# A change to a kernel

A Trainium2 kernel in raw Bass. Each change is traced through the code before it is run; then its result is given, and at the end why.

## The inputs

From the reference program:

~~~python
D_MODEL = 1024
BATCH = 1
SEQ = 512
DEPTH = 2
GLA_HEADS = 4
GLA_DK = 64
GLA_DV = 128
GLA_RANK = 16
GLA_TAU = 16.0
GLA_CHUNK = 64
DIFF_HEADS = 4
DIFF_DH = 64
DIFF_DV = 2 * DIFF_DH
Q_BLOCK = 128
A_QK = GLA_HEADS * GLA_DK
A_V = GLA_HEADS * GLA_DV
B_QK = DIFF_HEADS * 2 * DIFF_DH
B_V = DIFF_HEADS * DIFF_DV
EVEN_IN = 2 * A_QK + 2 * A_V + GLA_RANK + 2 * B_QK + B_V
EVEN_MIX = A_V + B_V
DIL_PATTERNS = ((128, 1), (512, 4), (2048, 16))
DIL_GROUPS = 3
DIL_HEADS = 4
DIL_DH = 128
ODD_IN = DIL_GROUPS * 3 * DIL_HEADS * DIL_DH
ODD_MIX = DIL_HEADS * DIL_DH
D_FF = 2816
CONV_W = 3
EPS = 1e-6
N_EVEN = (DEPTH + 1) // 2
N_ODD = DEPTH // 2
GRID_W = 64
CTX_LEN = 256
HEAD_DIM = 64
ATTN_WIDTH = D_MODEL // 2
N_Q_HEADS = ATTN_WIDTH // HEAD_DIM
N_KV_HEADS = 2
Q_GROUP = N_Q_HEADS // N_KV_HEADS
KV_WIDTH = N_KV_HEADS * HEAD_DIM
ATTN_SCALE = HEAD_DIM ** -0.5
ROPE_THETA = 10000.0
POOL_WINDOWS = (2, 4, 8, 16)
POOL_WIDTH = D_MODEL - ATTN_WIDTH
CHUNK = 128
N_MOD = 9
def setup_inputs(seed=0):
    out = dict(first_inputs(seed))
    for name, value in second_inputs(seed + 1).items():
        if name != "x":
            out[name + "_2"] = value
    return out
def setup_inputs(seed=0):
    import zlib
    import numpy as np
    out = dict(_drawn_inputs(seed))
    spreads = {}
    factors = {'norm_ffn': 2.999,
     'ev_b_a': 2.961,
     'ev_gla_gain': 6.311,
     'ev_dq_gain': 4.566,
     'ev_dk_gain': 4.969,
     'ev_lq1': 6.184,
     'ev_lk1': 8.0,
     'ev_diff_gain': 4.793,
     'od_q_gain': 8.0,
     'od_k_gain': 8.0,
     'ffn_conv_b': 6.192,
     'ctx_2': 8.0,
     'c_ctx_2': 4.253,
     'b_mod_2': 5.589,
     'norm_g_2': 3.245,
     'qk_norm_g_2': 8.0,
     'pool_scale_2': 8.0,
     'v_norm_g_2': 21.575,
     'b_sp_2': 31.081,
     'ev_lq2': 8.0,
     'ev_lk2': 8.0}
    for name, (base, spread) in spreads.items():
        noise = np.random.default_rng([zlib.crc32(name.encode()), seed]).standard_normal(out[name].shape)
        drawn = base * np.exp(spread * noise) if base else spread * noise
        out[name] = __import__('jax').numpy.asarray(drawn.astype(out[name].dtype))
    for name, factor in factors.items():
        out[name] = (out[name] * factor).astype(out[name].dtype)
    return out
~~~

## The kernel

This version passes the check below. Parts that the changes do not touch are left out, as marked.

~~~python
from contextlib import ExitStack
import numpy as np
import concourse.bass as bass
from concourse import mybir
F32 = mybir.dt.float32
F32R = mybir.dt.float32r
U32 = mybir.dt.uint32
ALU = mybir.AluOpType
ACT = mybir.ActivationFunctionType
AX_X = mybir.AxisListType.X
P = 128
D = 1024
DC = D // P
S = 512
TT = S // P
CTX = 256
FF = 2816
FC = FF // P
# ... lines 19 to 71 left out
SPLIT = {}
# ... lines 73 to 77 left out
    SPLIT[_name] = (_n, _k)
# ... lines 79 to 87 left out
NPAR = _n
# ... lines 89 to 94 left out
SM_MAX, SM_SUM = 8, 12
# ... lines 96 to 102 left out
def build(nc, stream, mod_stream, c_rows, params, xT, ctxT, keep, k_even, k_odd, k_a, w_a2, pool_w, w_spT, b_sp, out):
    def ts(i, n):
        return bass.ts(i, n)
    with ExitStack() as es:
# ... lines 107 to 111 left out
        h_hi = sb("h_hi", [P, DC, S], F32R)
# ... lines 113 to 116 left out
        stg = sb("stg", [P, 2, S])
# ... lines 118 to 120 left out
        par = sb("par", [P, NPAR])
# ... lines 122 to 125 left out
        ident_r = sb("ident_r", [P, P], F32R)
        causal_r = sb("causal_r", [P, P], F32R)
        small = sb("small", [P, 64])
        crow = sb("crow", [P, 2, D])
        mraw = sb("mraw", [P, 2, D])
        ident = kp[:, KC_IDENT:KC_IDENT + P]
# ... lines 132 to 147 left out
        stgh = stg[:].rearrange("p b (h n) -> p (b h) n", n=HS)
        (aq, ak, sag, bq, bk, av, bv, arT, wa2, ke, gt, decay, attm, gb, kk, kkT, gst) = scope([
            ("aq", [P, 2, S]), ("ak", [P, 2, S]), ("sag", [P, 4, S]), ("bq", [P, 4, S]), ("bk", [P, 4, S]),
            ("av", [P, TT, S]), ("bv", [P, TT, S]), ("arT", [16, S]), ("wa2", [16, 256]), ("ke", [P, NEVEN]),
            ("gt", [P, 4, S]), ("decay", [P, 2, 8]), ("attm", [P, 2, S]), ("gb", [P, 2, S]), ("kk", [P, 2, S]),
            ("kkT", [P, 2, S]), ("gst", [P, 2, 7, P])])
        _, *dtmp = scope([("below", [P, 24 * S + S + 256 + NEVEN + 4 * S + 16 + 2 * S]),
                          ("dP", [P, 2, 2 * S]), ("dW", [P, 2, S]), ("dWT", [P, 2, S])])
        oq, okk, ov, ko, ko_r, oP, oW, oWT, oo = scope([
            ("oq", [P, 6, S]), ("okk", [P, 6, S]), ("ov", [P, 3, TT, 256]), ("ko", [P, NODD]), ("ko_r", [P, NODD], F32R),
            ("oP", [P, 2, 768]), ("oW", [P, 2, 768]), ("oWT", [P, 2, 768]), ("oo", [P, 4, S])])
# ... lines 159 to 165 stand in the diff
            ("u", [P, 8, S]), ("vt", [P, TT, D]), ("wsp", [P, 8, P]), ("bsp", [P, 8, P]), ("sv", [P, 2, S]),
            ("vss", [P, 16])])
        pairs = [es.enter_context(nc.psum_tensor(f"banks{i}", [P, 2, 512], F32)) for i in range(4)]
        flat = [p_[:].rearrange("p b n -> p (b n)") for p_ in pairs]
        bank = [pairs[i // 2][:, i % 2, :] for i in range(8)]
        acc = [[bank[0], bank[1]], [bank[2], bank[3]]]
        aux = bank[4:8]
# ... lines 173 to 178 left out
        stg_ready = sem("stg_ready")
# ... lines 180 to 209 left out
        def att_sems(n):
            return {k: sem(f"{n}_{k}") for k in ("scores", "negmax", "probs", "weights", "turned", "copied", "mixed",
                                                 "taken")}
        def hn_sems(n):
            return {k: sem(f"{n}_{k}") for k in ("sq", "stat", "rstd", "out")}
        sem_diff, sem_odd, sem_a = att_sems("diff"), att_sems("odd"), att_sems("rope")
# ... lines 216 to 220 left out
            n += k
        gla = {k: sem(f"gla_{k}") for k in ("la", "abs", "b", "eb", "kk", "turned", "copied", "kv", "state", "att",
                                            "masked", "out", "taken", "lastdiff")}
        lam_sem = {k: sem(f"lam_{k}") for k in ("prod", "sum", "exp")}
        rope = {k: sem(f"rope_{k}") for k in ("rot", "done")}
        poolm = {k: sem(f"poolm_{k}") for k in ("diff", "mixed")}
# ... lines 227 to 233 stand in the diff
            r = NORM_ROUND[norm]
            if r is None:
                e.wait_ge(ctx_loaded if norm == "ctx0" else x_loaded[c], 16)
            else:
                e.wait_ge(x_written, written(r, c, first_half))
        def w_hi(s):
# ... lines 240 to 246 left out
        def norm_scale(norm, c):
            if norm in PLAIN:
                return par[:, PLAIN[norm] + c:PLAIN[norm] + c + 1]
# ... lines 250 to 261 left out
        def _(sp):
# ... lines 263 to 279 left out
            sp.wait_ge(stg_ready, SPLIT["conv1"][0] + 1)
# ... lines 281 to 287 left out
        def _(pe):
            mm = nc.tensor.matmul
# ... lines 290 to 306 left out
            def unit_ready(norm, u):
                pe.wait_ge(hi_done, SPLIT[norm][0] + u + 1)
                pe.wait_ge(lo_done, SPLIT[norm][0] + u + 1)
            def stat(norm, k):
# ... lines 311 to 315 left out
                mm(aux[0][:, a:b], mean_of[D], ss[:, a:b], start=True, stop=True).then_inc(stat_done, 1)
# ... lines 317 to 429 left out
            def attention(sems, n0, end, scores, nblocks, w_ap, mix):
                def score(n):
                    if n >= n0 + 2:
                        pe.wait_ge(sems["probs"], n - 1)
                    scores(n, acc[n % 2]).then_inc(sems["scores"], 1)
                def turn(n):
                    pe.wait_ge(sems["weights"], n + 1)
                    if n >= 1:
                        pe.wait_ge(sems["copied"], n)
                    for b in range(nblocks(n)):
                        last = nc.tensor.transpose(aux[b // 4][:, (b % 4) * P:(b % 4) * P + P],
                                                   w_ap[:, n % 2, b * P:(b + 1) * P], ident)
                    last.then_inc(sems["turned"], 1)
                def mixed(n):
                    pe.wait_ge(sems["copied"], n + 1)
                    mix(n).then_inc(sems["mixed"], 1)
                score(n0)
                score(n0 + 1)
                for n in range(n0, end):
                    if n + 2 < end:
                        score(n + 2)
                    turn(n)
                    if n > n0:
                        mixed(n - 1)
                mixed(end - 1)
            def masked(dst, lhsT, rhs, col, mask):
                mm(dst, lhsT, rhs, start=True, stop=False)
                w = mask.shape[1]
                return mm(dst[:, col:col + w], ident_r[:], mask, start=False, stop=True)
# ... lines 459 to 477 left out
            for p in range(2):
# ... lines 479 to 481 left out
                last.then_inc(gla["turned"], 1)
            pe.wait_ge(gla["copied"], 2)
# ... lines 484 to 493 left out
            def gla_att(hd):
                p, b = hd // 2, 64 * (hd % 2)
                if hd >= 2:
                    pe.wait_ge(gla["masked"], hd - 1)
                for t in range(TT):
                    tk = slice(t * P, (t + 1) * P)
                    last = mm(aux[hd % 2][:, tk], ak[b:b + 64, p, tk], aq[b:b + 64, p, tk], start=True, stop=True)
# ... lines 501 to 503 left out
            for hd in range(4):
# ... lines 505 to 507 left out
                pe.wait_ge(gla["masked"], hd + 1)
                if hd >= 2:
                    pe.wait_ge(gla["taken"], hd - 1)
                o = aux[2 + hd % 2]
                for t in range(TT):
                    tk = slice(t * P, (t + 1) * P)
                    last = mm(o[:, tk], av[:, t, hd * P:(hd + 1) * P], attm[:, hd % 2, tk], start=True, stop=False,
                              skip_group_check=True)
                    for n in (2 * t, 2 * t + 1):
                        if n:
                            last = mm(o[:, 64 * n:64 * n + 64], gst[b:b + 64, p, n - 1, :],
                                      aq[b:b + 64, p, 64 * n:64 * n + 64], start=False, stop=True,
                                      skip_group_check=True)
                last.then_inc(gla["out"], 1)
            head_stats("gla", range(4), 128)
            pe.wait_ge(lam_sem["prod"], 1)
            mm(aux[2][:, 0:2], ones, small[:, 0:2], start=True, stop=True).then_inc(lam_sem["sum"], 1)
            pe.wait_ge(hn["out"], HN["qk"][0] + 8)
# ... lines 526 to 533 stand in the diff
                if t == 0 and hd >= 2:
                    pe.wait_ge(sem_diff["taken"], hd - 1)
                for b in range(t + 1):
                    last = mm(aux[2 + hd % 2][:, t * P:(t + 1) * P], bv[:, b, hd * P:(hd + 1) * P],
                              dtmp[2][:, n % 2, b * P:(b + 1) * P], start=(b == 0), stop=(b == t))
                return last
            pe.wait_ge(masks_ready, 2)
            attention(sem_diff, 0, 16, diff_scores, lambda n: DIFF_U[n][1] + 1, dtmp[1], diff_mix)
            head_stats("diff", range(4), 128)
            halved("cffn0", h_hi, h_lo, DC, SPLIT["even"][0])
            ffn("conv0", S, lead=2)
            last_halved("conv0", "mix1")
            for ps in range(2):
                s = slab_of(f"odd_in{ps}")
                for i in range(6):
                    if ps or i >= 2:
                        slab_out(s + i, (s + i) % 2, h_hi, h_lo, DC, S)
                    if i:
                        head_stats(f"odd{ps}", [2 * i - 2, 2 * i - 1], 128)
                for g in range(3):
                    cls = [slice(t * P, (t + 1) * P) if g == 0 else slice(t, S, 4) for t in range(4)]
# ... lines 555 to 559 left out
                def odd_scores(n, dst):
                    hh, r = ODD_U[n % 8]
                    masked(dst[0], oq[:, hh, r:S:4], okk[:, hh, :], 0, ko_r[:, KO_NEAR + r * S:KO_NEAR + (r + 1) * S])
# ... lines 563 to 566 left out
                def odd_mix(n):
                    hh, r = ODD_U[n % 8]
                    if r == 0 and n // 4 >= 2:
                        pe.wait_ge(sem_odd["taken"], n // 4 - 1)
# ... lines 571 to 576 left out
                attention(sem_odd, 8 * ps, 8 * ps + 8, odd_scores, lambda n: 6, oW, odd_mix)
# ... lines 578 to 604 left out
            def rotate(i):
# ... lines 606 to 608 left out
                src = qa[:, i, :] if i < 4 else kall[:, CTX:]
                mm(aux[2 + i % 2][:], ka[:, KA_ROT:KA_ROT + P], src, start=True, stop=True).then_inc(rope["rot"], 1)
# ... lines 611 to 613 left out
            slab_out(s + 3, (s + 3) % 2, h_hi, h_lo, DC, S)
# ... lines 615 to 617 left out
            slab_out(s + 4, (s + 4) % 2, h_hi, h_lo, DC, S)
# ... lines 619 to 622 left out
            for kc in range(DC):
                pe.wait_ge(hc_hi_done, kc + 1)
                pe.wait_ge(hc_lo_done, kc + 1)
                three(acc[slot][0][:, 0:CTX], w_tile(whi, slot, kc, 0), w_tile(wlo, slot, kc, 0), hc_hi[:, kc, :],
                      hc_lo[:, kc, :], kc == 0, kc == 7)
            for i in range(2):
                o = acc[slot][1][:, P * i:P * i + P]
                for kc in range(DC):
                    a_h, a_l = hc_hi[:, kc, i * P:(i + 1) * P], hc_lo[:, kc, i * P:(i + 1) * P]
                    mm(o, a_h, w_tile(whi, slot, kc, 1), start=(kc == 0), stop=False)
                    mm(o, a_l, w_tile(whi, slot, kc, 1), start=False, stop=False)
                    last = mm(o, a_h, w_tile(wlo, slot, kc, 1), start=False, stop=(kc == 7))
            last.then_inc(slab_done, 1)
            head_stats("ctx", [0], 64, CTX)
# ... lines 637 to 663 stand in the diff
            ffn("ffn10", S, lead=2)
            last_halved("ffn10", "m11")
            s = slab_of("c_in")
            for i in range(2, 6):
                slab_tokens(s + i, (s + i) % 2, toks)
            for i in (6, 7):
                slab_out(s + i, (s + i) % 2, h_hi, h_lo, DC, S)
            pe.wait_ge(cmix["v"], TT)
            pe.wait_ge(stage_loaded, 112)
            for g in range(8):
                if g >= 2:
                    pe.wait_ge(cmix["sv"], g - 1)
                for t in range(TT):
                    last = mm(aux[2 + g % 2][:, t * P:(t + 1) * P], vt[:, t, g * P:(g + 1) * P], wsp[:, g, :],
                              start=True, stop=True)
                last.then_inc(cmix["mixed"], 1)
            halved("m12", h_hi, h_lo, DC, SPLIT["c"][0])
# ... lines 681 to 683 left out
        def _(act):
            step = [0]
            def link(ins):
                step[0] += 1
                ins.then_inc(act_step, 1)
                act.wait_ge(act_step, step[0])
            A = nc.scalar.activation
            def split_next(s, i2=0):
                if s + 2 < NSLAB:
                    act.wait_ge(raw_loaded[s % 2], 16 * ((s + 2) // 2 + 1) + 8 * i2)
                    act.wait_ge(slab_done, s + 1 + i2)
                    A(whi[:, s % 2, :], raw[:, s % 2, :], ACT.Copy).then_inc(whi_done, 1)
            def square(norm, k):
                c, a, b = SUMS[norm][k]
                x_ready(act, norm, c, first_half=(a == 0 and b == HS and norm in HALVED))
                if k == 0:
                    if STAT_AT[norm]:
                        act.wait_ge(stat_done, STAT_AT[norm])
                    dst = ss[:, a:b]
                else:
                    if k >= 3:
                        act.wait_ge(sum_done, SUM_AT[norm] + k - 2)
                    dst = sq[:, k % 2, a:b]
                A(dst, res[TOKENS[norm]][:, c, a:b], ACT.Square).then_inc(sq_ready, 1)
            def split_extra(s):
                act.wait_ge(raw_loaded[s % 2], 16 * (s // 2 + 1))
                A(w_hi(s), raw[:, s % 2, :], ACT.Copy).then_inc(whi_done, 1)
# ... lines 711 to 717 left out
            def inverse(name, k=0):
# ... lines 719 to 723 left out
                inv_rms(aux[0][:, a:b], r, r).then_inc(rstd_ready, 1)
            def unit_hi(norm, u):
                c, a, b = UNITS[norm][u]
                n = SPLIT[norm][0] + u
                act.wait_ge(stg_ready, n + 1)
                shift = norm_shift(norm, c)
                if shift is None:
                    A(h_hi[:, c, a:b], stgh[:, u % 4, :], ACT.Copy).then_inc(hi_done, 1)
                else:
                    A(h_hi[:, c, a:b], stgh[:, u % 4, :], ACT.Identity, bias=shift).then_inc(hi_done, 1)
# ... lines 734 to 761 left out
            def split_hi(n, dst, T=S):
                act.wait_ge(stg_ready, n + 1)
                A(dst, stg[:, n % 2, 0:T], ACT.Copy).then_inc(hi_done, 1)
# ... lines 765 to 768 left out
            def head_inverse(n, T=S):
# ... lines 770 to 773 left out
                inv_rms(aux[n % 2][:, 0:T], r, r).then_inc(hn["rstd"], 1)
# ... lines 775 to 802 left out
            def ffn(name, kind, T, layer, middle=None, early=None, each=None):
                s0, n0 = slab_of(name), SPLIT[name][0]
                def chunk(s, slot, c, i2, n, dst):
# ... lines 806 to 812 left out
                    if kind == "conv":
                        wc = PC["conv_w"] + layer * 3 * 2 * FC
                        bc = PC["conv_b"] + layer * 2 * FC
                        act.wait_ge(stg_ready, n - 1 + i2)
                        A(cg[:, b, 0:T], g, ACT.Identity, scale=par[:, bass.ds(wc + 2 * 2 * FC + c + i2, 1)],
                          bias=par[:, bass.ds(bc + c + i2, 1)]).then_inc(center_done, 1)
                        A(cv[:, b, 0:T], v, ACT.Identity, scale=par[:, bass.ds(wc + 2 * 2 * FC + FC + c + i2, 1)],
                          bias=par[:, bass.ds(bc + FC + c + i2, 1)]).then_inc(center_done, 1)
                    else:
                        act.wait_ge(stg_ready, n - 1 + i2)
# ... lines 823 to 829 left out
                    act.wait_ge(stg_ready, n + 1 + i2)
                    A(dst, stg[:, b, 0:T], ACT.Copy).then_inc(hi_done, 1)
# ... lines 832 to 867 left out
            def attention(sems, n0, end, width, ncomp, scale, p_ap, wt_ap):
                def expo(n):
                    act.wait_ge(sems["negmax"], n + 1)
                    if n >= n0 + 2:
                        act.wait_ge(sems["weights"], n - 1)
                    b = n % 2
                    for c in range(ncomp):
                        w = width(n)
                        last = A(p_ap[:, b, c * S:c * S + w], flat[b][:, c * S:c * S + w], ACT.Exp, scale=scale,
                                 bias=small[:, SM_MAX + 2 * b + c:SM_MAX + 2 * b + c + 1],
                                 accum_out=small[:, SM_SUM + 4 * b + c:SM_SUM + 4 * b + c + 1])
                    last.then_inc(sems["probs"], 1)
                def copy(n):
                    act.wait_ge(sems["turned"], n + 1)
                    if n >= 2:
                        act.wait_ge(sems["mixed"], n - 1)
                    w = width(n)
                    A(wt_ap[:, n % 2, 0:w], flat[2][:, 0:w], ACT.Copy).then_inc(sems["copied"], 1)
                expo(n0)
                for n in range(n0, end):
                    if n + 1 < end:
                        expo(n + 1)
                    copy(n)
# ... lines 891 to 896 left out
            act.dma_start(par[:], params).then_inc(par_loaded, 16)
# ... lines 898 to 901 left out
            for b in range(2):
                act.wait_ge(raw_loaded[b], 16)
                A(whi[:, b, :], raw[:, b, :], ACT.Copy).then_inc(whi_done, 1)
# ... lines 905 to 928 left out
            def gla_pair(p):
# ... lines 930 to 934 left out
                A(kk[:, p, :], gt[:, 1, :], ACT.Ln, bias=ones[:, 0:1]).then_inc(gla["abs"], 1)
# ... lines 936 to 941 left out
                A(gt[:, 3, :], gt[:, 2, :], ACT.Exp, scale=1.0 / 16).then_inc(gla["lastdiff"], 1)
            for i in range(4):
                s = slab_of("even_in", 9 + i)
                act.wait_ge(slab_done, s + 1)
                dst = (av, av, bv, bv)[i]
# ... lines 947 to 954 left out
            for p in range(2):
                act.wait_ge(gla["turned"], p + 1)
                A(kkT[:, p, :], aux[2 + p][:], ACT.Copy).then_inc(gla["copied"], 1)
            head_norm("gla", [gt[:, j, :] for j in range(4)], ready=lambda i: act.wait_ge(gla["taken"], i + 1))
# ... lines 959 to 961 left out
            A(small[:, 2:4], aux[2][:, 0:2], ACT.Exp).then_inc(lam_sem["exp"], 1)
            attention(sem_diff, 0, 16, lambda n: (DIFF_U[n][1] + 1) * P, 2, 0.125, dtmp[0], dtmp[2])
            head_norm("diff", [bq[:, j, :] for j in range(4)], ready=lambda i: act.wait_ge(sem_diff["taken"], i + 1))
# ... lines 965 to 972 left out
            for ps in range(2):
                nm = f"odd_in{ps}"
                if ps:
                    act.wait_ge(sem_odd["mixed"], 8)
# ... lines 977 to 988 left out
                attention(sem_odd, 8 * ps, 8 * ps + 8, lambda n: 768, 1, 128.0 ** -0.5, oP, oWT)
# ... lines 990 to 1010 left out
            def m00_units(k):
                for u in m00_units_at(k):
                    c, a, b = UNITS["m00"][u]
                    act.wait_ge(m00_y, u + 1)
                    A(h_hi[:, c, a:b], stgh[:, 1 + 2 * (u % 2), :], ACT.Identity, bias=norm_shift("m00", c))\
# ... lines 1016 to 1025 left out
            for i in range(2):
                take("a_in", i, qa[:, 2 * i, :])
                head_step("a", 2 * i, slab_of("a_in", i), [qa[:, 2 * i, :], qa[:, 2 * i + 1, :]])
            act.dma_start(wpool[:], pool_w.rearrange("g p n -> p g n")).then_inc(stage_loaded, 16)
            act.wait_ge(ctx_normed, 8)
            for c in range(4):
                A(hc_hi[:, c, :], cx[:, c, :], ACT.Copy).then_inc(hc_hi_done, 1)
            take("a_in", 2, kall[:, CTX:])
            head_step("a", 4, slab_of("a_in", 2), [kall[:, CTX:]])
            for c in range(4, 8):
                A(hc_hi[:, c, :], cx[:, c, :], ACT.Copy).then_inc(hc_hi_done, 1)
            take("a_in", 3, pp[:, 0, 8:8 + S])
            head_inverse(HN["a"][0] + 4)
            take("a_in", 4, pp[:, 2, 8:8 + S])
            act.wait_ge(slab_done, slab_of("ctx_kv") + 1)
            head_square(HN["ctx"][0], acc[slab_of("ctx_kv") % 2][0][:, 0:CTX], CTX)
            take("ctx_kv", 0, kall[:, 0:CTX], w=CTX)
# ... lines 1043 to 1051 stand in the diff
            ffn("ffn10", "swiglu", S, 0)
            halved("m11", ACT.Gelu_apprx_tanh)
            def c_u(i):
                s = slab_of("c_in", i if i < 2 else i + 4)
                act.wait_ge(slab_done, s + 1)
                for j in range(2):
                    A(u[:, 2 * i + j, :], acc[s % 2][j][:], ACT.Gelu_apprx_tanh)
# ... lines 1059 to 1063 left out
            for i in range(4):
                s = slab_of("c_in", 2 + i)
                act.wait_ge(slab_done, s + 1)
                for j in range(2):
                    A(vt[:, 2 * j:2 * j + 2, 256 * i:256 * i + 256],
                      acc[s % 2][j][:].rearrange("p (t n) -> p t n", n=256), ACT.Gelu_apprx_tanh)
# ... lines 1070 to 1072 left out
            for t in range(TT):
                A(sv[:].rearrange("p b n -> p (b n)"), vt[:, t, :], ACT.Square, accum_out=vss[:, t:t + 1])\
                    .then_inc(cmix["ss"], 1)
                act.wait_ge(cmix["ss"], t + 1)
            link(A(vss[:, 4:8], vss[:, 0:4], ACT.Ln, scale=1.0 / D, bias=par[:, PC["eps"]:PC["eps"] + 1]))
            A(vss[:, 8:12], vss[:, 4:8], ACT.Exp, scale=-0.5).then_inc(cmix["rs"], 1)
            act.wait_ge(cmix["rs"], 1)
            for t in range(2):
                A(vt[:, t, :], vt[:, t, :], ACT.Copy, scale=vss[:, 8 + t:9 + t]).then_inc(cmix["v"], 1)
# ... lines 1082 to 1089 left out
        def _(dve):
            V = nc.vector
            step = [0]
            def link(ins):
                step[0] += 1
                ins.then_inc(dve_step, 1)
                dve.wait_ge(dve_step, step[0])
# ... lines 1097 to 1103 left out
            def stg_free(n):
                if n >= 2:
                    dve.wait_ge(hi_done, n - 1)
                    dve.wait_ge(lo_done, n - 1)
# ... lines 1108 to 1117 left out
            def unit_y(norm, u):
# ... lines 1119 to 1126 left out
                V.scalar_tensor_tensor(out=stgh[:, u % 4, :], in0=res[TOKENS[norm]][:, c, a:b], scalar=norm_scale(norm, c),
                                       in1=rstd[:, RSTD_SLOT[norm], a:b], op0=ALU.mult, op1=ALU.mult)\
                    .then_inc(stg_ready, 1)
            def unit_lo(norm, u):
                c, a, b = UNITS[norm][u]
                dve.wait_ge(hi_done, SPLIT[norm][0] + u + 1)
# ... lines 1133 to 1145 left out
            def residual_half(s, r, gate, first_half, order):
# ... lines 1147 to 1151 left out
                for j in range(2):
# ... lines 1153 to 1157 left out
                    if gate is None:
                        ins = V.tensor_tensor(y, ps, y, ALU.add)
                    else:
                        ins = V.scalar_tensor_tensor(out=y, in0=ps, scalar=gates[:, gate, c:c + 1], in1=y, op0=ALU.mult,
# ... lines 1162 to 1198 left out
            def residual(s, r, T, gate):
                i = s[1]
                dve.wait_ge(slab_done, s[0] + i + 1)
                for j in range(2):
# ... lines 1203 to 1206 left out
                    if gate is None:
                        ins = V.tensor_tensor(y[:, c, :], ps, y[:, c, :], ALU.add)
                    else:
                        ins = V.scalar_tensor_tensor(out=y[:, c, :], in0=ps, scalar=gates[:, gate, c:c + 1],
# ... lines 1211 to 1230 left out
            def adapt(norms, halves):
                for n, ly, j, w in norms:
                    k = 72 * ly + 8 * (3 * j + 1)
                    g = par[:, PC["norm_g"] + 24 * ly + 8 * j:PC["norm_g"] + 24 * ly + 8 * j + 8]
                    V.scalar_tensor_tensor(out=modA[:, n, :], in0=modT[:, k:k + 8, w], scalar=1.0, in1=g, op0=ALU.add,
                                           op1=ALU.mult).then_inc(small_ready, 1)
# ... lines 1237 to 1242 left out
            def ffn(name, kind, T, layer, gate, middle=None, early=None, each=None):
                s0, n0 = slab_of(name), SPLIT[name][0]
                def chunk(s, slot, c, i2, n):
                    b = n % 2
                    g, v = acc[slot][0], acc[slot][1]
                    if kind == "conv":
                        wc = PC["conv_w"] + layer * 3 * 2 * FC
                        k0 = CONV_CH[name] + c
                        for h, (buf, ps) in enumerate(((cg, g), (cv, v))):
                            dve.wait_ge(center_done, 2 * k0 + h + 1 + 2 * i2)
                            for tap, sh in ((1, 1), (0, 2)):
                                if sh == 2:
                                    dve.wait_ge(tap_done, 4 * k0 + 2 * h + 1 + 4 * i2)
                                V.scalar_tensor_tensor(
                                    out=buf[:, b, sh:T], in0=ps[:, 0:T - sh],
                                    scalar=par[:, bass.ds(wc + tap * 2 * FC + h * FC + c + i2, 1)],
                                    in1=buf[:, b, sh:T], op0=ALU.mult, op1=ALU.add).then_inc(tap_done, 1)
# ... lines 1260 to 1267 left out
                    V.tensor_tensor(stg[:, b, 0:T], sg[:, b, 0:T], right, ALU.mult).then_inc(stg_ready, 1)
# ... lines 1269 to 1305 left out
            def head_out(name, i, src, gain, dst, T=S):
                n = HN[name][0] + i
                dve.wait_ge(hn["rstd"], n + 1)
                V.scalar_tensor_tensor(out=dst, in0=src, scalar=gain, in1=rstd[:, n % 2, 0:T], op0=ALU.mult,
                                       op1=ALU.mult).then_inc(hn["out"], 1)
# ... lines 1311 to 1313 left out
            def attention(sems, n0, end, ncomp, scale, p_ap, w_ap, nblocks, after):
                def negmax(n):
                    b = n % 2
                    dve.wait_ge(sems["scores"], n + 1)
                    if n >= n0 + 2:
                        dve.wait_ge(sems["probs"], n - 1)
                    if n >= 1:
                        dve.wait_ge(sems["negmax"], n)
                    if ncomp == 2:
                        w = nblocks(n) * P
                        link(V.tensor_reduce(small[:, 40:42], pairs[b][:, :, 0:w], AX_X, ALU.max))
                    else:
                        link(V.tensor_reduce(small[:, 40:41], flat[b][:, 0:768], AX_X, ALU.max))
                    V.tensor_scalar(small[:, SM_MAX + 2 * b:SM_MAX + 2 * b + ncomp], small[:, 40:40 + ncomp], -scale, None,
                                    ALU.mult).then_inc(sems["negmax"], 1)
                def weights(n):
                    b = n % 2
                    dve.wait_ge(sems["probs"], n + 1)
                    if n >= n0 + 2:
                        dve.wait_ge(sems["turned"], n - 1)
                    w = nblocks(n) * P
                    sums = small[:, SM_SUM + 4 * b:SM_SUM + 4 * b + ncomp]
                    if n >= 1:
                        dve.wait_ge(sems["weights"], n)
                    link(V.reciprocal(small[:, 44:44 + ncomp], sums))
                    if ncomp == 2:
                        link(V.tensor_tensor(small[:, 46:47], small[:, 45:46], small[:, 5:6], ALU.mult))
                        link(V.tensor_scalar(w_ap[:, b, 0:w], p_ap[:, b, 0:w], small[:, 44:45], None, ALU.mult))
                        V.scalar_tensor_tensor(out=w_ap[:, b, 0:w], in0=p_ap[:, b, S:S + w], scalar=small[:, 46:47],
                                               in1=w_ap[:, b, 0:w], op0=ALU.mult, op1=ALU.add)\
                            .then_inc(sems["weights"], 1)
                    else:
                        V.tensor_scalar(w_ap[:, b, 0:w], p_ap[:, b, 0:w], small[:, 44:45], None, ALU.mult)\
                            .then_inc(sems["weights"], 1)
                negmax(n0)
                for n in range(n0, end):
                    if n + 1 < end:
                        negmax(n + 1)
                    weights(n)
                    if n >= n0 + 2:
                        after(n - 2)
                after(end - 2)
                after(end - 1)
# ... lines 1357 to 1363 left out
            V.tensor_copy(ident_r[:], ident).then_inc(masks_ready, 1)
            V.tensor_copy(causal_r[:], causal).then_inc(masks_ready, 1)
# ... lines 1366 to 1393 left out
            def gla_pair(p):
# ... lines 1395 to 1407 left out
                V.tensor_tensor(kk[:, p, :], ak[:, p, :], gt[:, 3, :], ALU.mult).then_inc(gla["kk"], 1)
                V.scalar_tensor_tensor(out=aq[:, p, :], in0=aq[:, p, :], scalar=0.125, in1=gt[:, 0, :],
                                       op0=ALU.mult, op1=ALU.mult).then_inc(gla["eb"], 1)
                V.tensor_tensor(ak[:, p, :], ak[:, p, :], gt[:, 1, :], ALU.mult).then_inc(gla["eb"], 1)
            for i in range(4):
                s = slab_of("even_in", 9 + i)
                dve.wait_ge(slab_done, s + 1)
                dst = (av, av, bv, bv)[i]
# ... lines 1416 to 1426 left out
            for n in range(7):
# ... lines 1428 to 1430 left out
                for hd in range(4):
# ... lines 1432 to 1435 left out
                    else:
                        ins = V.scalar_tensor_tensor(out=gst[b:b + 64, p, n, :], in0=gst[b:b + 64, p, n - 1, :],
# ... lines 1438 to 1441 left out
            for hd in range(4):
# ... lines 1443 to 1448 left out
                last.then_inc(gla["masked"], 1)
                if hd >= 1:
                    dve.wait_ge(gla["out"], hd)
                    V.tensor_copy(gt[:, hd - 1, :], aux[2 + (hd - 1) % 2][:]).then_inc(gla["taken"], 1)
            dve.wait_ge(gla["out"], 4)
            V.tensor_copy(gt[:, 3, :], aux[3][:]).then_inc(gla["taken"], 1)
            dve.wait_ge(gla["taken"], 4)
# ... lines 1456 to 1459 left out
            for j in range(4):
                stg_free(n0 + j)
                V.tensor_tensor(stg[:, (n0 + j) % 2, :], gt[:, j, :], sag[:, j, :], ALU.mult).then_inc(stg_ready, 1)
# ... lines 1463 to 1465 left out
            def diff_after(n):
                hd, t = DIFF_U[n]
                if t == TT - 1:
                    dve.wait_ge(sem_diff["mixed"], n + 1)
                    V.tensor_copy(bq[:, hd, :], aux[2 + hd % 2][:]).then_inc(sem_diff["taken"], 1)
            attention(sem_diff, 0, 16, 2, 0.125, dtmp[0], dtmp[1], lambda n: DIFF_U[n][1] + 1, diff_after)
            dve.wait_ge(sem_diff["taken"], 4)
# ... lines 1473 to 1476 left out
            for j in range(4):
                free(j)
                V.tensor_copy(stg[:, (n0 + 4 + j) % 2, :], bq[:, j, :]).then_inc(stg_ready, 1)
# ... lines 1480 to 1482 left out
            for ps in range(2):
                nm = f"odd_in{ps}"
                if ps:
                    dve.wait_ge(sem_odd["mixed"], 8)
# ... lines 1487 to 1505 left out
                def odd_after(n):
                    hh, r = ODD_U[n % 8]
                    if r == 3:
                        dve.wait_ge(sem_odd["mixed"], n + 1)
                        V.tensor_copy(oo[:, n // 4, :].rearrange("p (n r) -> p r n", r=4),
                                      aux[2 + hh][:].rearrange("p (r n) -> p r n", r=4)).then_inc(sem_odd["taken"], 1)
                attention(sem_odd, 8 * ps, 8 * ps + 8, 1, 128.0 ** -0.5, oP, oW, lambda n: 6, odd_after)
            dve.wait_ge(sem_odd["taken"], 4)
            n0 = SPLIT["odd"][0]
            for j in range(4):
                stg_free(n0 + j)
                V.tensor_copy(stg[:, (n0 + j) % 2, :], oo[:, j, :]).then_inc(stg_ready, 1)
# ... lines 1518 to 1559 left out
            def rotary(i):
                t_ = qa[:, i, :] if i < 4 else kall[:, CTX:]
                dve.wait_ge(rope["rot"], i + 1)
                if i:
                    dve.wait_ge(rope["done"], i)
                link(V.tensor_tensor(rot[:, 0, :], aux[2 + i % 2][:], ka[:, KA_SIN:KA_SIN + S], ALU.mult))
                link(V.tensor_tensor(rot[:, 1, :], t_, ka[:, KA_COS:KA_COS + S], ALU.mult))
                V.tensor_tensor(t_, rot[:, 0, :], rot[:, 1, :], ALU.add).then_inc(rope["done"], 1)
            take("a_in", 0, qa[:, 1, :])
            take("a_in", 1, qa[:, 3, :])
# ... lines 1570 to 1574 left out
            for c in range(8):
# ... lines 1576 to 1578 left out
                if c == 3:
                    take("a_in", 2, vall[:, 2:6, :].rearrange("p t n -> p (t n)"))
# ... lines 1581 to 1584 left out
                rotary(i)
            take("a_in", 3, pp[:, 1, 8:8 + S])
            a_out(4)
            for i in range(2, 4):
                rotary(i)
            take("a_in", 4, pp[:, 3, 8:8 + S])
            rotary(4)
# ... lines 1592 to 1615 stand in the diff
            halved("m10", 3)
            ffn("ffn10", "swiglu", S, 0, 4, early=lambda: adapt([(7, 1, 2, 0)], [(6, 1, 2, 0)]))
            halved("m11", 4)
            for i in range(8):
                s = slab_of("c_in", i)
                dve.wait_ge(whi_done, s + 3)
                split_next(s)
                if i == 5:
                    dve.wait_ge(cmix["rs"], 1)
                    for t in range(2, TT):
                        V.tensor_scalar(vt[:, t, :], vt[:, t, :], vss[:, 8 + t:9 + t], None, ALU.mult)\
# ... lines 1627 to 1629 left out
            n0 = SPLIT["c"][0]
            for g in range(8):
                dve.wait_ge(cmix["mixed"], g + 1)
                src = aux[2 + g % 2][:].rearrange("p (t n) -> p t n", n=P)
                V.scalar_tensor_tensor(out=sv[:, g % 2, :].rearrange("p (t n) -> p t n", n=P), in0=src,
                                       scalar=par[:, vn + g:vn + g + 1],
                                       in1=bsp[:, g:g + 1, :].to_broadcast([P, TT, P]), op0=ALU.mult, op1=ALU.add)\
                    .then_inc(cmix["sv"], 1)
                dve.wait_ge(cmix["sv"], g + 1)
                stg_free(n0 + g)
                V.tensor_tensor(stg[:, (n0 + g) % 2, :], sv[:, g % 2, :], u[:, g, :], ALU.mult).then_inc(stg_ready, 1)
# ... lines 1641 to 1644 left out
        def _(pool):
# ... lines 1646 to 1648 left out
            def link(ins):
                step[0] += 1
                ins.then_inc(pool_step, 1)
                pool.wait_ge(pool_step, step[0])
# ... lines 1653 to 1721 left out
            for g, win in enumerate(POOL_WINDOWS):
                src, k, bufs = pp[:, g, :], 1, [pa, pb]
                while k < win:
                    dst = bufs[0][:]
# ... lines 1726 to 1731 left out
                G.tensor_tensor(pd[:, g, :], pd[:, g, :], pp[:, g, 8:8 + S], ALU.subtract).then_inc(poolm["diff"], 1)
# ... lines 1733 to 1757 left out
def wide(w, at, n):
    return [slab(w, [(at + 256 * i, at + 256 * i + 256)]) for i in range(n)]
def weight_stream(i):
# ... lines 1761 to 1764 left out
    s += wide(ev, 0, 2) + wide(ev, 1024, 2) + wide(ev, 1552, 2) + wide(ev, 2064, 2)
    s += wide(ev, 512, 2) + wide(ev, 2576, 2)
    s += wide(g["ev_w_out"][0], 0, 4)
    s += ffn_slabs(g["ffn_w_up"][0], g["ffn_w_down"][0])
    for ps in range(2):
        for grp in range(3):
            for q in range(2):
                s += wide(od, (grp * 3 + q) * 512 + 256 * ps, 1)
        for grp in range(3):
            s += wide(od, (grp * 3 + 2) * 512 + 256 * ps, 1)
    s += wide(g["od_w_out"][0], 0, 4)
    s += ffn_slabs(g["ffn_w_up"][1], g["ffn_w_down"][1])
    s += ffn_slabs(w13[0, 0], w2[0, 0])
    s += ffn_slabs(w13[0, 0], w2[0, 0])
    pair = [(64 * h, 64 * h + 64) for j in range(4) for h in (j, j + 4)]
# ... lines 1780 to 1786 stand in the diff
    s += wide(wc, 0, 2) + wide(wc, 1024, 4) + wide(wc, 512, 2) + wide(g["w_out_c_2"][0], 0, 4)
    s += ffn_slabs(w13[1, 1], w2[1, 1])
    assert len(s) == NSLAB
    return np.stack(s)
def modulation_stream(w_mod):
    w = np.asarray(w_mod).reshape(2, D, N_MOD * DC, P).transpose(0, 2, 3, 1)
    return np.ascontiguousarray(w).reshape(NBLOCK, P, D)
def parameter_table(i):
    g = {k: np.asarray(v) for k, v in i.items()}
    def both(a):
        return np.concatenate([a.reshape(-1), a.reshape(-1)])
    parts = {
# ... lines 1799 to 1803 left out
        "qkn": np.concatenate([both(g["qk_norm_g_2"][0, 0]), both(g["qk_norm_g_2"][0, 1])]),
# ... lines 1805 to 1813 left out
def constants():
# ... lines 1815 to 1835 left out
    rows, cols = (t // 64).astype(np.float32), (t % 64).astype(np.float32)
# ... lines 1837 to 1875 left out
~~~

## The check

Each version is built for the chip and then run in the instruction-level simulator with its race detector on. The run must end, and the outputs must be finite and agree with the reference within bounds. A version can fail by a data race, a semaphore race, a deadlock, NaN or inf, wrong values, a read of memory that it has not written, or a refusal by the build. The simulator fills memory that was never written with NaN and refuses most reads of bytes that still belong to an earlier tile.

## Change 1, to the kernel above

~~~diff
--- before.py
+++ after.py
@@ -159,7 +159,7 @@
         qa, kall, vall, pp, pa, pb, pd, ka, wpool, rot, aP, aW, aWT = scope([
             ("qa", [P, 4, S]), ("kall", [P, CTX + S]), ("vall", [P, 6, P]), ("pp", [P, 4, 16 + S]),
             ("pa", [P, 16 + S]), ("pb", [P, 16 + S]), ("pd", [P, 4, S]), ("ka", [P, NA]), ("wpool", [P, 4, P]),
-            ("rot", [P, 2, S]), ("aP", [P, 2, 768]), ("aW", [P, 2, 768]), ("aWT", [P, 2, 768])])
+            ("rot", [P, 2, S]), ("aP", [P, 2, 768]), ("aW", [P, 2, 768]), ("aWT", [P, 4, 768])])
         _, hc_hi, hc_lo = scope([("below_hc", [P, 26 * S + 224]), ("hc_hi", [P, DC, CTX], F32R),
                                  ("hc_lo", [P, DC, CTX], F32R)])
         u, vt, wsp, bsp, sv, vss = scope([
@@ -227,7 +227,7 @@
         cmix = {k: sem(f"cmix_{k}") for k in ("ss", "rs", "v", "mixed", "sv")}
         DIFF_U = [(hd, t) for hd in range(4) for t in range(TT)]
         ODD_U = [(hh, r) for hh in range(2) for r in range(4)]
-        A_U = [(hd, t) for hd in range(8) for t in range(TT)]
+        A_U = [(j + 4 * g, t) for j in range(4) for t in range(TT) for g in range(2)]
         def slab_of(name, i=0):
             return PLAN[name][0] + i
         def x_ready(e, norm, c, first_half=False):
@@ -526,8 +526,10 @@
             def diff_scores(n, dst):
                 hd, t = DIFF_U[n]
                 for c in range(2):
-                    last = masked(dst[c][:, 0:(t + 1) * P], bq[64 * c:64 * c + 64, hd, t * P:(t + 1) * P],
-                                  bk[64 * c:64 * c + 64, hd, 0:(t + 1) * P], t * P, causal_r[:])
+                    mm(dst[c][:, 0:(t + 1) * P], bq[64 * c:64 * c + 64, hd, t * P:(t + 1) * P],
+                       bk[64 * c:64 * c + 64, hd, 0:(t + 1) * P], start=True, stop=False)
+                for c in range(2):
+                    last = mm(dst[c][:, t * P:(t + 1) * P], ident_r[:], causal_r[:], start=False, stop=True)
                 return last
             def diff_mix(n):
                 hd, t = DIFF_U[n]
@@ -637,27 +639,51 @@
             projections_taken(pe, "ctx_kv")
             pe.wait_ge(rope["done"], 5)
             pe.wait_ge(hn["out"], HN["ctx"][0] + 1)
-            def a_scores(n, dst):
-                hd, t = A_U[n]
-                b = 64 * (hd // 4)
-                q = qa[b:b + 64, hd % 4, t * P:(t + 1) * P]
-                mm(dst[0][:], q, kall[b:b + 64, 0:512], start=True, stop=True)
-                return mm(dst[1][:, 0:256], q, kall[b:b + 64, 512:768], start=True, stop=True)
-            def a_mix(n):
-                hd, t = A_U[n]
-                b = 64 * (hd // 4)
-                if t == 0 and hd >= 2:
-                    pe.wait_ge(sem_a["taken"], hd - 1)
+            def a_scores(p):
+                if p:
+                    pe.wait_ge(sem_a["probs"], 2 * p)
+                hd, t = A_U[2 * p]
+                for dst, a, b in ((0, 0, 512), (1, 512, 768)):
+                    for g in range(2):
+                        h = slice(64 * g, 64 * g + 64)
+                        last = mm(acc[g][dst][:, 0:b - a], qa[h, hd, t * P:(t + 1) * P], kall[h, a:b], start=True,
+                                  stop=True)
+                        if dst:
+                            last.then_inc(sem_a["scores"], 1)
+            def a_turn(n):
+                pe.wait_ge(sem_a["weights"], n + 1)
+                if n:
+                    pe.wait_ge(sem_a["copied"], n)
+                for b in range(6):
+                    last = nc.tensor.transpose(aux[b // 4][:, (b % 4) * P:(b % 4) * P + P],
+                                               aW[:, n % 2, b * P:(b + 1) * P], ident)
+                last.then_inc(sem_a["turned"], 1)
+            def a_mix(p):
+                j, t = A_U[2 * p]
+                if t == 0 and j >= 2:
+                    pe.wait_ge(stg_ready, SPLIT["a"][0] + j - 1)
+                pe.wait_ge(sem_a["copied"], 2 * p + 2)
                 for k in range(6):
-                    last = mm(aux[2 + hd % 2][b:b + 64, t * P:(t + 1) * P], vall[:, k, b:b + 64],
-                              aWT[:, n % 2, k * P:(k + 1) * P], start=(k == 0), stop=(k == 5))
-                return last
-            attention(sem_a, 0, 32, a_scores, lambda n: 6, aW, a_mix)
-            for g in range(4):
+                    for g in range(2):
+                        last = mm(aux[2 + j % 2][64 * g:64 * g + 64, t * P:(t + 1) * P], vall[:, k, 64 * g:64 * g + 64],
+                                  aWT[:, (2 * p + g) % 4, k * P:(k + 1) * P], start=(k == 0), stop=(k == 5))
+                last.then_inc(sem_a["mixed"], 1)
+            def pool_mix(g):
                 pe.wait_ge(poolm["diff"], g + 1)
-                mm(acc[g // 2][g % 2][:], wpool[:, g, :], pd[:, g, :], start=True, stop=True)\
-                    .then_inc(poolm["mixed"], 1)
-            pe.wait_ge(stg_ready, SPLIT["a"][0] + 8)
+                pe.wait_ge(stg_ready, SPLIT["a"][0] + 3 + g)
+                mm(aux[2][:], wpool[:, g, :], pd[:, g, :], start=True, stop=True).then_inc(poolm["mixed"], 1)
+            a_scores(0)
+            for p in range(16):
+                if p < 15:
+                    a_scores(p + 1)
+                a_turn(2 * p)
+                if p:
+                    a_mix(p - 1)
+                if p >= 13:
+                    pool_mix(p - 13)
+                a_turn(2 * p + 1)
+            pool_mix(3)
+            a_mix(15)
             halved("m02", h_hi, h_lo, DC, SPLIT["a"][0])
             ffn("ffn01", S, lead=2)
             last_halved("ffn01", "m10")
@@ -1043,9 +1069,30 @@
             head_inverse(HN["ctx"][0], CTX)
             hn_count[0] += 1
             projections_taken(act, "ctx_kv")
-            attention(sem_a, 0, 32, lambda n: 768, 1, 0.125, aP, aWT)
-            for j in range(8):
-                split_hi(SPLIT["a"][0] + j, h_hi[:, j, :])
+            def a_exp(n):
+                act.wait_ge(sem_a["negmax"], n + 1)
+                if n >= 2:
+                    act.wait_ge(sem_a["weights"], n - 1)
+                b = n % 2
+                A(aP[:, b, :], flat[b][:, 0:768], ACT.Exp, scale=0.125, bias=small[:, SM_MAX + 2 * b:SM_MAX + 2 * b + 1],
+                  accum_out=small[:, SM_SUM + 4 * b:SM_SUM + 4 * b + 1]).then_inc(sem_a["probs"], 1)
+            def a_copy(n):
+                act.wait_ge(sem_a["turned"], n + 1)
+                if n >= 4:
+                    act.wait_ge(sem_a["mixed"], n // 2 - 1)
+                A(aWT[:, n % 4, :], flat[2][:, 0:768], ACT.Copy).then_inc(sem_a["copied"], 1)
+            n0 = SPLIT["a"][0]
+            a_exp(0)
+            for n in range(32):
+                if n < 31:
+                    a_exp(n + 1)
+                a_copy(n)
+                if n in (11, 19, 27):
+                    split_hi(n0 + n // 8 - 1, h_hi[:, n // 8 - 1, :])
+                if n in (29, 31):
+                    split_hi(n0 + n // 2 - 11, h_hi[:, n // 2 - 11, :])
+            for j in (5, 6, 7):
+                split_hi(n0 + j, h_hi[:, j, :])
             halved("m02", ACT.Silu)
             ffn("ffn01", "swiglu", S, 0)
             halved("m10", ACT.Silu)
@@ -1592,24 +1639,51 @@
             take("ctx_kv", 0, vall[:, 0:2, :].rearrange("p t n -> p (t n)"), w=CTX)
             head_out("ctx", 0, kall[:, 0:CTX], par[:, qn + 1:qn + 2], kall[:, 0:CTX], CTX)
             projections_taken(dve, "ctx_kv")
+            n0 = SPLIT["a"][0]
             def a_after(n):
-                hd, t = A_U[n]
-                if t == TT - 1:
-                    b = 64 * (hd // 4)
-                    dve.wait_ge(sem_a["mixed"], n + 1)
-                    V.tensor_copy(qa[b:b + 64, hd % 4, :], aux[2 + hd % 2][b:b + 64, :]).then_inc(sem_a["taken"], 1)
-            attention(sem_a, 0, 32, 1, 0.125, aP, aW, lambda n: 6, a_after)
-            dve.wait_ge(sem_a["taken"], 8)
-            n0 = SPLIT["a"][0]
-            for j in range(4):
-                stg_free(n0 + j)
-                V.tensor_copy(stg[:, (n0 + j) % 2, :], qa[:, j, :]).then_inc(stg_ready, 1)
-            for g in range(4):
+                j, t = A_U[n - 2]
+                if n % 8 == 0:
+                    dve.wait_ge(sem_a["mixed"], n // 2)
+                    u_ = j if j < 3 else 7
+                    stg_free(n0 + u_)
+                    V.tensor_copy(stg[:, (n0 + u_) % 2, :], aux[2 + j % 2][:]).then_inc(stg_ready, 1)
+            def pool_out(g):
                 dve.wait_ge(poolm["mixed"], g + 1)
-                stg_free(n0 + 4 + g)
+                stg_free(n0 + 3 + g)
                 pc = PC["pool_scale"] + g
-                V.tensor_scalar(stg[:, (n0 + 4 + g) % 2, :], acc[g // 2][g % 2][:], par[:, pc:pc + 1], None,
-                                ALU.mult).then_inc(stg_ready, 1)
+                V.tensor_scalar(stg[:, (n0 + 3 + g) % 2, :], aux[2][:], par[:, pc:pc + 1], None, ALU.mult)\
+                    .then_inc(stg_ready, 1)
+            def a_negmax(n):
+                b = n % 2
+                dve.wait_ge(sem_a["scores"], n + 1)
+                if n >= 2:
+                    dve.wait_ge(sem_a["probs"], n - 1)
+                if n >= 1:
+                    dve.wait_ge(sem_a["negmax"], n)
+                link(V.tensor_reduce(small[:, 40:41], flat[b][:, 0:768], AX_X, ALU.max))
+                V.tensor_scalar(small[:, SM_MAX + 2 * b:SM_MAX + 2 * b + 1], small[:, 40:41], -0.125, None,
+                                ALU.mult).then_inc(sem_a["negmax"], 1)
+            def a_weights(n):
+                b = n % 2
+                dve.wait_ge(sem_a["probs"], n + 1)
+                if n >= 2:
+                    dve.wait_ge(sem_a["turned"], n - 1)
+                if n >= 1:
+                    dve.wait_ge(sem_a["weights"], n)
+                link(V.reciprocal(small[:, 44:45], small[:, SM_SUM + 4 * b:SM_SUM + 4 * b + 1]))
+                V.tensor_scalar(aW[:, b, :], aP[:, b, :], small[:, 44:45], None, ALU.mult).then_inc(sem_a["weights"], 1)
+            a_negmax(0)
+            for n in range(32):
+                if n < 31:
+                    a_negmax(n + 1)
+                a_weights(n)
+                if n in (10, 18, 26):
+                    a_after(n // 8 * 8)
+                if n in (29, 31):
+                    pool_out(n // 2 - 14)
+            pool_out(2)
+            pool_out(3)
+            a_after(32)
             halved("m02", 2)
             ffn("ffn01", "swiglu", S, 0, 3,
                 early=lambda: adapt([(5, 1, 0, 0), (6, 1, 1, 0)], [(4, 1, 0, 0), (5, 1, 1, 0)]))
@@ -1780,7 +1854,8 @@
     s += [slab(wa, pair[0:4]), slab(wa, pair[4:8])] + wide(wa, 512, 1) + wide(wa, 768, 2)
     s += wide(wa, 512, 1)
     woa = g["w_out_a_2"][0]
-    s += wide(np.concatenate([woa[a:b] for a, b in pair] + [woa[512:]]), 0, 4)
+    rows = [woa[a:b] for a, b in pair]
+    s += wide(np.concatenate(rows[:6] + [woa[512:]] + rows[6:]), 0, 4)
     s += ffn_slabs(w13[0, 1], w2[0, 1])
     s += ffn_slabs(w13[1, 0], w2[1, 0])
     wc = g["w_in_c_2"][0]
~~~

### Trace

1. Hunks in order.
 - `aWT` grows from [P,2,768] to [P,4,768].
 - `A_U` becomes `(j + 4*g, t)`, with g innermost.
 - `diff_scores` issues both score matmuls, then both masks.
 - PE rope section: `a_scores`, `a_turn`, `a_mix`, `pool_mix`. Scores use banks 0-3, turns banks 4-5, mixes banks 6-7, and the pool product moves to bank 6. `mixed` now counts pairs, and the `taken` wait becomes `stg_ready`.
 - ACT: `a_exp`, `a_copy`, with `split_hi` spread through the loop.
 - DVE: `a_after` copies straight to `stg`; `pool_out`, `a_negmax` and `a_weights` are new.
 - Host: the row order of `w_out_a_2` changes.

2. Space. Before `aP` the scope holds 2048+768+768+2112+528+528+2048+NA+512+1024 = 9836+500+NA = 10336+NA floats. NA is not printed; rotation, sine and cosine alone give at least 1152. With that figure `aP` starts at 11488, `aW` at 13024 and `aWT` at 14560, ending at 17632. `hc_lo` ends at 13536+4096 = 17632. The `dtmp` scope has 15872 floats in its `below` S-terms alone, plus 4096 for its three buffers, so it reaches further. The growth sets no new maximum unless NA is much larger. Do slots 2-3 of `aWT` hit live `hc_lo`? Its last reader is the `ctx_kv` matmul on PE. `a_copy(2)` waits `turned` 3, from a later PE instruction, and the Trainium skill's TensorE page states that matmuls complete in program order. That overlap is ordered.

3. `A_U`: n = 8j+2t+g. `A_U[2*p]` gives (j,t), because g=0 there. For p=0 (0,0), for p=7 (1,3), for p=15 (3,3). Partition half g of `qa[:, j]` is head j+4g, matching `pair`. Unit n=2p+g uses slot n%2=g, so `acc[g]` is `flat[n%2]`. The indices agree.

4. `diff_scores`: `dst[0]` and `dst[1]` are separate banks. Each gets start=True, then start=False over columns t*P to (t+1)*P, as `masked` did with col=t*P. The two K=64 matmuls sit on different row tiles but in different banks, so the row-tile collision case does not arise. Values are unchanged.

5. `a_scores(p)`: the four matmuls go to banks 0, 2, 1, 3. The bank-1 matmul raises `scores` to 2p+1, the bank-3 one to 2p+2. DVE may read banks 0-1 at 2p+1 while PE writes bank 3, which is disjoint. Reuse waits `probs` 2p, covering exp(2p-2) and exp(2p-1). Each exp followed its `negmax`, so both reads of each pair of banks are finished.

6. Turns and copies: `a_turn(n)` waits `copied` n before rewriting banks 4-5. `a_copy(n)` writes slot n%4, last used by unit n-4 in pair n//2-2, and `mixed >= n//2-1` covers that pair: n=4 needs 1, n=5 needs 1, n=31 needs 14. `a_mix(p)` waits `copied` 2p+2 and reads slots 2p%4 and (2p+1)%4. Those are right.

7. `small` and staging buffers: `a_negmax(n)` waits `probs` n-1 before reusing SM_MAX slot b, and `negmax` n before column 40. `a_weights(n)` waits `weights` n before column 44 and `turned` n-1 before `aW`. `a_exp(n)` waits `weights` n-1 before `aP` and SM_SUM. Same-engine reads after `tensor_reduce` and `reciprocal` go through `link`. No wait of the old helper is lost.

8. `a_mix` accumulation: two groups are open in one bank, at partitions 0-63 and 64-127. Does the second start=True clear the first's bits? The Trainium skill's PSUM page says first_mm clears the bank only over the quadrants written, and that groups in different quadrants are independent. The halves occupy quadrants 0-1 and 2-3. Both use K=128, so they are column tiles, not different row tiles. Start at a later t clears bits of closed column groups, not data. The sums hold; whether a group check is quadrant-aware is not printed.

9. Banks 6-7 handover. j=2 starts at p=8 and waits `stg_ready` n0+1, set by `a_after(8)`, which reads `aux[2]` after `mixed` 4. j=3 at p=12 waits n0+2, set by `a_after(16)` for `aux[3]`. `pool_mix(0)` waits n0+3, set by `a_after(24)`, before overwriting `aux[2]`; `pool_mix(g)` waits n0+3+g, which is `pool_out(g-1)`. For bank 6 at the first rope mix, `rope["done"]` 5 covers the rotary readers.

10. Liveness, first trips. PE `a_scores(1)` needs `probs` 2: ACT issues exp(0) and exp(1) before copy(0). `a_scores(2)` needs exp(3), which ACT issues after copy(1), whose `turned` 2 comes at the end of p=0. Middle: `a_after(24)` at DVE n=26 needs `mixed` 12 from `a_mix(11)` at p=12; PE needs only `copied` 24 for it. `stg_free(n0+2)` needs `hi_done` n0+1, from ACT's split at n=11.

11. Liveness, tail. At p=14 `pool_mix(1)` waits n0+4 from `pool_out(0)` at DVE n=29, after `a_weights(29)`. That needs `turned` 28 (p=13) and exp(29), which ACT issues before copy(28). `a_negmax(30)` needs `scores` 31 from `a_scores(15)`, issued at the head of p=14. At p=15 `pool_mix(2)` waits n0+5 from `pool_out(1)`, after `a_weights(31)`: `turned` 30 is there from p=14, and exp(31) precedes copy(30). `pool_out(2)` needs `hi_done` n0+4, from ACT n=29. `pool_out(3)` needs n0+5, from ACT n=31 after `turned` 32, with turn(31) issued before `pool_mix(3)`. `a_after(32)` needs `mixed` 16 and `hi_done` n0+6, from the j=5 split. No cycle appears.

12. Split order: staging units are 0,1,2 from attention, 3-6 pool, 7 for j=3. ACT gives 11//8-1=0, 1, 2, then 29//2-11=3, 31//2-11=4, then 5-7. `rows[:6]` is three chunks, then 512 pool rows, then `rows[6:]`: chunks 0-2, 3-6, 7. They match. The low halves are on lines not printed; no DVE low split stood in the removed block.

13. Removed `stg_ready` n0+8 before `halved`: it protected banks 0-3 while DVE read the pool products there. Those banks are now last read by exp(31), covered by `weights` 32 in turn(31). Banks 6 and 7 may still be being read when `halved` begins. The `m12` call enters `halved` with the same two banks' last readers pending, its `cmix["sv"]` waits reaching only g-1, and chunk 7's `hi_done` follows the last read. `halved` itself is left out.

14. `h_hi` is written from ACT n=11, after `turned` 12, so every earlier PE read of `h_hi` is complete. `sem_a["taken"]` is no longer incremented and `mixed` reaches 16; no printed waiter asks for more. The wsp/bsp load's wait is not printed.

15. No fault is found. The riskiest access is the overlapped column-tile accumulation with `pool_mix` sharing bank 6, closed by the quadrant rule and `pe.wait_ge(stg_ready, SPLIT["a"][0] + 3 + g)`. The forecast is a pass, with residual risk in unseen waits on the changed semaphores.

Verdict before the run: it passes the check (chance of passing: 83 in 100).

### Result

The version passed the check.

## Why change 1 passed

A near version deadlocked:

~~~text
DeadlockException: Deadlock detected!
simulate(): machine quiescent with 13 timeline(s) still parked — deadlock:
  Core 0: DVE waits for ACT, ACT waits for DVE.
  The program has branches, so an instruction said to be still to come may never run.
  Core 0: DVE is stuck at I-23501 (EventSemaphore, just before kernel.py:1649): hi_done (Sem108) is 188 and must be >= 194. ACT I-17680 (Activation, kernel.py:790) would add 1, but comes 4 instructions after I-17674, where ACT is stuck; 117 more instructions would add to it.
[cut]
~~~

From that version to this one:

~~~diff
--- before.py
+++ after.py
@@ -1642,5 +1642,5 @@
             n0 = SPLIT["a"][0]
             def a_after(n):
-                j, t = A_U[n - 1]
+                j, t = A_U[n - 2]
                 if n % 8 == 0:
                     dve.wait_ge(sem_a["mixed"], n // 2)
~~~

The easiest break was the index that picks the staging unit. `A_U` puts g innermost, so even entries hold j and odd entries hold j+4. `a_after` runs with n = 8, 16, 24, 32. `j, t = A_U[n - 2]` reads entries 6, 14, 22, 30 and gives j = 0, 1, 2, 3. `u_ = j if j < 3 else 7` then gives units 0, 1, 2, 7, the order in which units are staged around the four pool units.

In the near version `A_U[n - 1]` gives j = 4, 5, 6, 7, so the first call already has u_ = 7. `stg_free(n0 + 7)` waits for `hi_done` n0+6. The message shows 188 against 194, which fits n0 = 188 with no unit of this group split yet. DVE stops inside `a_after(8)`, after `a_negmax(11)` and `a_weights(10)`. ACT is likely held in `a_exp(12)`, waiting for `negmax` 13, ahead of the split that would raise `hi_done`. Neither can move.

The rule comes from the code: `stg_free(n)` waits for n-1 splits, so n must be the number of units already staged. In this version the first call waits for no unit of its own group, and each later wait is met by a split ACT can already reach.

The trace in hindsight. The forecast was right. Steps 10 and 11 decided it, with step 12 for unit order: recounted, their `mixed`, `hi_done`, `turned` and `stg_ready` values hold. The gap is that step 3 evaluates only `A_U[2*p]`, and steps 9 to 12 take units 0, 1, 2, 7 for `a_after` without evaluating `A_U[n - 2]`, the very line the near version had wrong. The result settles for the simulator the doubts left in step 2 (NA), step 8 (group check), step 13 (`halved`) and step 14 (load wait), which rested on left-out lines or, for step 8, on a check that is not printed; it settles nothing about the chip.

To carry over. When a unit list is reordered so that an inner index alternates between two halves, evaluate every lookup into it at its real arguments, and check that the staging number derived from it equals the count of units already staged before its wait.
